# A change to a kernel

A Trainium2 kernel in raw Bass. Each change is traced through the code before it is run; then its result is given, and at the end why.

## The inputs

From the reference program:

~~~python
D_MODEL = 1024
BATCH = 1
SEQ = 512
DEPTH = 2
N_MIXERS = 2
HEAD_DIM = 64
ROPE_THETA = 10000.0
NORM_EPS = 1e-6
Q_BLOCK = 128
NSA_Q_HEADS = D_MODEL // HEAD_DIM
NSA_KV_HEADS = 4
NSA_GROUP = NSA_Q_HEADS // NSA_KV_HEADS
CMP_BLOCK = 32
CMP_STRIDE = 16
CMP_HIDDEN = 4 * HEAD_DIM
SEL_BLOCK = 64
SEL_TOPK = 8
SEL_Q_CHUNK = 32
NSA_WINDOW = 512
NSA_IN = NSA_Q_HEADS * HEAD_DIM + 6 * NSA_KV_HEADS * HEAD_DIM + 3 * NSA_Q_HEADS
SWA_Q_HEADS = D_MODEL // HEAD_DIM
SWA_KV_HEADS = 2
SWA_GROUP = SWA_Q_HEADS // SWA_KV_HEADS
SWA_WINDOW = 128
SWA_IN = SWA_Q_HEADS * HEAD_DIM + 2 * SWA_KV_HEADS * HEAD_DIM
MLP_HIDDEN = 4 * D_MODEL
DEPTH_2 = 1
N_MEM = 256
MIX_WIDTH = D_MODEL
POOL_WIDTH = MIX_WIDTH // 2
POOL_GROUPS = 4
POOL_GROUP_DIM = POOL_WIDTH // POOL_GROUPS
POOL_WINDOWS = (2, 4, 8, 16)
GLA_VALUE_WIDTH = MIX_WIDTH - POOL_WIDTH
GLA_KEY_WIDTH = GLA_VALUE_WIDTH // 2
GLA_HEADS = 4
GLA_DK = GLA_KEY_WIDTH // GLA_HEADS
GLA_DV = GLA_VALUE_WIDTH // GLA_HEADS
def setup_inputs(seed=0):
    out = dict(first_inputs(seed))
    for name, value in second_inputs(seed + 1).items():
        if name != "x":
            out[name + "_2"] = value
    return out
def setup_inputs(seed=0):
    import zlib
    import numpy as np
    out = dict(_drawn_inputs(seed))
    spreads = {}
    factors = {'nsa_phi_b1': 8.0,
     'nsa_phi_b2': 4.213,
     'swa_sinks': 4.701,
     'norm_mix_w_2': 2.809,
     'pool_scale_2': 6.114,
     'gk_b_2': 5.683,
     'gla_norm_w_2': 7.009,
     'norm_xattn_w_2': 8.0,
     'norm_mem_w_2': 8.0,
     'norm_ffn_w_2': 3.079,
     'ffn_conv_b_2': 26.8}
    for name, (base, spread) in spreads.items():
        noise = np.random.default_rng([zlib.crc32(name.encode()), seed]).standard_normal(out[name].shape)
        drawn = base * np.exp(spread * noise) if base else spread * noise
        out[name] = __import__('jax').numpy.asarray(drawn.astype(out[name].dtype))
    for name, factor in factors.items():
        out[name] = (out[name] * factor).astype(out[name].dtype)
    return out
~~~

## The kernel

This version passes the check below. Parts that the changes do not touch are left out, as marked.

~~~python
from contextlib import ExitStack
import concourse.bass as bass
import numpy as np
from concourse import mybir
F32 = mybir.dt.float32
F32R = mybir.dt.float32r
I32 = mybir.dt.int32
ALU = mybir.AluOpType
ACT = mybir.ActivationFunctionType
X = mybir.AxisListType.X
P = 128
D = 1024
S = 512
DC = D // P
SC = S // P
HD = 64
# ... lines 17 to 23 left out
RING = 4
# ... lines 25 to 29 left out
UNITS_MIX_IN = 17
# ... lines 31 to 33 left out
FF_GROUPS = (8, 8, 6)
# ... lines 35 to 39 left out
FIRST = {}
_n = 0
for _name, _count in STAGES:
    FIRST[_name] = _n
# ... lines 44 to 77 left out
class Plan:
    def __init__(self, name, before=None):
# ... lines 80 to 89 left out
        self.scored, self.expd, self.turn, self.copy = [], [], [], []
        self.s_free, self.t_free, self.nth = [], [], []
        last_s, last_t, n = {}, {}, self.nth0
        for w, (g, kind, j) in enumerate(self.works):
            cmp = kind == "cmp"
            banks = (1, 2) if cmp else sorted({self.s_bank(w, b) for _, b, _ in self.blocks})
# ... lines 96 to 124 left out
        self.after, self.values = {}, []
# ... lines 126 to 154 left out
    def pair_of(self, unit):
# ... lines 156 to 166 left out
class Count:
    def __init__(self, sem, start=0):
        self.sem, self.base, self.turn, self.per, self.inner = sem, start, None, 0, 0
    def add(self, n=1):
# ... lines 171 to 178 left out
        self.turn, self.per, self.inner = turn, per, 0
    def leave(self, turns):
        assert self.inner == self.per, f"{self.sem}: {self.inner} in a turn, not {self.per}"
        self.base += self.per * turns
        self.turn, self.inner = None, 0
# ... lines 184 to 194 left out
def build(nc, src, out):
    ctx = ExitStack()
    sb0 = (nc.sbuf_base + 63) // 64 * 64
    def at(name, kib, shape, dt=F32):
        return nc.alloc_sbuf_tensor_at(name, shape, dt, offset=sb0 + int(kib * KB))
    def sem(name):
        return ctx.enter_context(nc.semaphore(name))
    def scratch(name, shape):
        return nc.dram_tensor(name, shape, F32, kind="Internal").ap()
    ps = ctx.enter_context(nc.psum_tensor("ps", [P, 8, S], F32))
    x = at("x", 0, [P, DC, S])
    ah = at("ah", 16, [P, DC, S], F32R)
    al = at("al", 32, [P, DC, S], F32R)
# ... lines 208 to 211 left out
    rs = at("rs", 112, [P, 2, S])
    tt = at("tt", 116, [P, 3, S])
    sq = at("sq", 122, [P, 2, S])
# ... lines 215 to 219 left out
    eps = at("eps", k1 + 0.875, [P, 1])
# ... lines 221 to 224 left out
    w0 = k1 + 2.5
    assert w0 + 68 <= 207.75, w0
    def small(name):
        a, b = COL[name]
        return sm[:, a:b]
# ... lines 230 to 237 left out
    pair = at("pair", w0, [P, 4, S])
# ... lines 239 to 279 left out
    po = at("po", 48, [P, 4, S])
    go = at("go", 56, [P, 4, S])
    mq = at("mq", w0, [P, 2, S])
    mk = at("mk", w0 + 4, [P, 2, S])
    mv = at("mv", w0 + 8, [P, SC, S])
    mr = at("mr", w0 + 16, [P, 4, S])
    lo_g = at("lo_g", w0 + 24, [16, S])
    gl = at("gl", w0 + 26, [P, 2, S])
    gl2 = at("gl2", w0 + 30, [P, 2, S])
    qd = at("qd", w0 + 34, [P, 2, S])
    kd = at("kd", w0 + 38, [P, 2, S])
    ke = at("ke", w0 + 42, [P, 2, S])
    ken = at("ken", w0 + 46, [P, SC, 2 * P])
# ... lines 293 to 299 stand in the diff
    xk = at("xk", w0 + 24, [P, DC, MEM])
    xv = at("xv", w0 + 32, [P, MC, D])
    xq = at("xq", w0 + 40, [P, DC, S])
    xp = at("xp", w0 + 56, [P, 2, MEM])
    xt = at("xt", w0 + 58, [P, 2, MC, S])
    xs = at("xs", w0 + 66, [P, 16, 4])
# ... lines 306 to 310 left out
    unit_used = sem("unit_used")
    evac = sem("evac")
    v_step = sem("v_step")
# ... lines 314 to 340 left out
    gla_inv = sem("gla_inv")
    gla_spread = sem("gla_spread")
    t_made = sem("t_made")
    high_made = sem("high_made")
    a_ready = sem("a_ready")
# ... lines 346 to 392 left out
    gate_sum = sem("gate_sum")
    gate_exp = sem("gate_exp")
    cum_exp = sem("cum_exp")
    silu_made = sem("silu_made")
    pooled = sem("pooled")
# ... lines 398 to 403 stand in the diff
    gla_scores = sem("gla_scores")
    chunk_kv = sem("chunk_kv")
    states = sem("states")
    gla_out = sem("gla_out")
    gla_o = sem("gla_o")
# ... lines 409 to 416 stand in the diff
    xp_normed = sem("xp_normed")
    xp_turned = sem("xp_turned")
    xt_made = sem("xt_made")
    xo_made = sem("xo_made")
    xo_split = sem("xo_split")
    conv_silu = sem("conv_silu")
    out_ready = sem("out_ready")
    out_kept = sem("out_kept")
    TAU = 2 * float(np.pi)
    TAU1 = 6.28125
    TAU2 = float(np.float32(np.round((TAU - TAU1) * 2 ** 21) / 2 ** 21))
    TAU3 = TAU - TAU1 - TAU2
# ... lines 429 to 435 stand in the diff
    FFN_BLOCKS = (("up", 0), ("down", 0), ("up", 1), ("down", 1), ("up", 2), ("down", 2))
    HEAD_SCALE = HD ** -0.5
    MLP_BLOCKS = (("up", 0), ("down", 0), ("up", 1), ("down", 1), ("up", 2), ("down", 2), ("up", 3), ("down", 3))
    ADA_NSA, ADA_MLP = 16, 64
    ADA_WORKS = {**{w: w for w in range(8)}, **{w + 6: w for w in range(8, 16)}}
# ... lines 441 to 459 left out
    def _(sp):
# ... lines 461 to 545 left out
        for n in range(2):
            sp.wait_ge(evac, 2 + n + 1)
# ... lines 548 to 621 left out
    def _(pool):
# ... lines 623 to 625 left out
        def attention(plan):
            def scale(w):
# ... lines 628 to 664 left out
    def _(pe):
        done = [0]
# ... lines 667 to 677 left out
        def products_t(bank, slot, high, low, tokens, ready=None):
# ... lines 679 to 688 left out
        def gemm(first, count, high, low, turned=False, tokens=S, ks=DC, ready=None):
            n0 = done[0] - first
            def one(u, slot):
                n = u + n0
                bank = (slot + n0) % RING
                bank_free(n)
                pe.wait_ge(lo_done, u + 1)
                if turned:
                    mm = products_t(bank, slot, high, low, tokens, ready)
                else:
                    mm = products(ps[:, bank, 0:tokens], slot, high, low, ks=ks, ready=ready)
                mm.then_inc(unit_used, 1)
            over_units(pe, first, first + count, one)
            done[0] += count
        def gemm_pairs(first, pairs, high, low, tokens=S):
            for u in range(first, first + 2 * pairs, 2):
                n, slot = done[0], u % RING
                pe.wait_ge(lo_done, u + 2)
                for i in range(tokens // P):
                    if i % 2 == 0:
                        bank_free(n + i // 2)
                    o = ps[:, (n + i // 2) % RING, i % 2 * 256:i % 2 * 256 + 256].rearrange("p (a f) -> p a f", a=2)
                    t = slice(i * P, (i + 1) * P)
                    for k in range(DC):
                        nc.tensor.matmul(o, high[:, k, t], wh[:, slot:slot + 2, k], start=k == 0, stop=False)
                        nc.tensor.matmul(o, high[:, k, t], wl[:, slot:slot + 2, k], start=False, stop=False)
                        mm = nc.tensor.matmul(o, low[:, k, t], wh[:, slot:slot + 2, k], start=False, stop=k == DC - 1)
                mm.then_inc(unit_used, 2)
                done[0] += tokens // P // 2
        squares = [0]
        gemms_squared = [0]
        def quarters(bank, squares_of, start, stop, tokens=S):
            for j in range(tokens // P):
                mm = nc.tensor.matmul(ps[32 * j:32 * j + 32, bank, 0:P], small("ones")[:, 0:32],
                                      squares_of[:, j * P:(j + 1) * P], start=start, stop=stop)
            return mm
        def spread_out(bank, inverses, tokens=S):
            rows = tokens // 4
            for j in range(tokens // P):
                mm = nc.tensor.matmul(ps[:, bank, j * P:(j + 1) * P],
                                      small("quarter")[0:rows, j:j + 1].to_broadcast([rows, P]), inverses[0:rows, 0:P],
                                      start=True, stop=True)
            return mm
# ... lines 732 to 745 left out
        def gemm_squared(first, high, low, slot, ready=None, ks=DC, midway=None):
            for c in range(DC):
                gemm(first + c, 1, high, low, ready=ready, ks=ks)
                if c == DC - 2 and midway:
                    midway()
            q = squares[0]
            pe.wait_ge(sq_added, 6 * (gemms_squared[0] + 1))
            quarters(4 + q % 2, sqs, True, False)
            pe.wait_ge(sq_made, DC * (q + 1))
            quarters(4 + q % 2, sq[:, 1], False, True).then_inc(sq_used, DC)
            gemms_squared[0] += 1
            squares[0] += 1
            root_spread(slot)
# ... lines 759 to 763 left out
        def attention(plan):
# ... lines 765 to 774 left out
            def score(w):
# ... lines 776 to 792 left out
                for i, b, col in plan.blocks:
                    bank = plan.s_bank(w, b)
# ... lines 795 to 830 left out
            def value(unit):
                g, kind, pair = unit
                bank = 6 + plan.pair_of(unit) % 2
                if kind == "cmp":
# ... lines 835 to 837 left out
                    nc.tensor.matmul(ps[:, bank], vb[:, g, pair * P:(pair + 1) * P], ptc[:],
                                     start=False, stop=plan.is_last(unit)).then_inc(pv_made, 1)
# ... lines 840 to 846 left out
                first = kind == 0
                if first and plan.pairs + plan.pair_of(unit) >= 2:
                    pe.wait_ge(o_split, plan.pairs + plan.pair_of(unit) - 1)
# ... lines 850 to 859 left out
            for t in range(len(works) + LAG + 1):
# ... lines 861 to 869 left out
                elif t == 0:
                    pe.wait_ge(evac, done[0])
                    for i in range(SC):
                        mm = nc.tensor.transpose(ps[:, 5, i * P:(i + 1) * P], v_t[:, i * P:(i + 1) * P], small("ident"))
# ... lines 874 to 921 left out
        gemm(u, RING, ah, al, ready=(a_ready, 0))
        gemm(u + RING, 4, ah, al)
        def compress(v, kind, half):
# ... lines 925 to 934 left out
            mm.then_inc(unit_used, 2)
# ... lines 936 to 959 left out
        products(ps[:, 7], (u + 28) % RING, ah, al).then_inc(unit_used, 1)
        attention(PLAN_NSA)
        gemm_squared(FIRST["nsa_out"], ah, al, 0, ready=(o_split, 0), midway=lambda: ada_late(0))
        square_sums()
        mlp("mlp0", 0)
        square_sums()
        gemm(FIRST["swa_in"], UNITS_SWA_IN, ah, al, ready=(a_ready, A_READY["swa_in"]))
        attention(PLAN_SWA)
        gemm_squared(FIRST["swa_out"], ah, al, 0, ready=(o_split, 2 * GROUPS))
        square_sums()
# ... lines 970 to 995 stand in the diff
                mm = nc.tensor.transpose(ps[:, 4 + c, i * P:(i + 1) * P], ke[:, c, i * P:(i + 1) * P], small("ident"))
        mm.then_inc(ke_turned, 1)
        for n in range(8):
# ... lines 999 to 1008 stand in the diff
                d = 64 * (h % 2)
                b, col = kv_place(n, h // 2)
# ... lines 1011 to 1039 stand in the diff
        gemm_pairs(FIRST["kv"] + 7, 4, mh, ml, tokens=MEM)
        gemm(FIRST["kv"] + 15, 1, mh, ml, tokens=MEM)
        pe.wait_ge(evac, done[0])
        def xscore(w):
            h, i = w // SC, w % SC
            if w >= 4:
# ... lines 1046 to 1075 left out
        for what, grp in FFN_BLOCKS:
# ... lines 1077 to 1080 left out
            else:
                ready = (hid_made, 64 + sum(FF_GROUPS[:grp]))
# ... lines 1083 to 1088 left out
    def _(dve):
        v = nc.vector
        chain = Count(v_step)
        banks = [0]
        units = [0]
# ... lines 1094 to 1099 left out
        def link(ins):
            dve.wait_ge(v_step, mark(ins))
        def rms(slot, tokens=S):
# ... lines 1103 to 1105 left out
            v.reciprocal(inv, inv).then_inc(inv_made, 1)
# ... lines 1107 to 1124 left out
        def norm(src_t, gain, shift, high, low, tokens=S, root=True, after=None):
# ... lines 1126 to 1136 left out
            for c in range(DC):
                if c + 2 < DC:
                    if c:
                        dve.wait_ge(a_ready, n0 + c)
# ... lines 1141 to 1147 left out
                op.then_inc(a_ready, 1)
            normed[0] += 1
        def bank():
            b = banks[0] % RING
            banks[0] += 1
            units[0] += 1
            dve.wait_ge(unit_used, units[0])
            return ps[:, b]
        def pair_banks(tokens=S):
            units[0] += 2
            dve.wait_ge(unit_used, units[0])
# ... lines 1159 to 1161 left out
        def banks_loop(count, one, steps=0):
            with dve.Fori(0, count // RING) as it:
                chain.enter(it, steps)
                for j in range(RING):
                    dve.wait_ge(unit_used, it * RING + (units[0] + j + 1))
# ... lines 1167 to 1194 left out
        v.tensor_copy(ident_r[:], small("ident"))
# ... lines 1196 to 1245 left out
        norm(x, coef_at(0, 0), coef_at(0, 1), ah, al, root=False, after=first_shift)
# ... lines 1247 to 1293 left out
        def attention(plan):
# ... lines 1295 to 1342 left out
            def copy(w):
                g, kind, j = works[w]
                if kind == "cmp":
                    return
                n = plan.nth[w]
                for b, (engine, cols) in enumerate(plan.copies):
                    if engine != "dve":
                        continue
                    dve.wait_ge(p_turned, plan.turn[w][b])
                    if plan.nsa and b == 2 and w in ADA_TURNS:
                        dve.wait_ge(ada_sum, 2 + ADA_TURNS[w])
                        ada_read_out(2 + ADA_TURNS[w], ps[:, plan.t_bank + b, 256:264])
                    pt_free(dve, plan, n)
                    v.tensor_copy(pt[:, n % 4, b * S:b * S + cols], ps[:, plan.t_bank + b, 0:cols]).then_inc(pt_dve, 1)
# ... lines 1357 to 1360 left out
            for t in range(len(works) + LAG + 3):
                def last():
# ... lines 1363 to 1383 left out
        def squared_out(one, meanwhile=None):
            for c in range(DC):
                one(c).then_inc(evac, 1)
# ... lines 1387 to 1414 left out
        def mlp(layer):
            hid = [32 * layer]
            for b, (what, grp) in enumerate(MLP_BLOCKS):
                def up(c):
                    k = hid[0]
                    t = rs[:, k % 2]
                    v.tensor_scalar(t, bank(), 0.0, None, ALU.max).then_inc(evac, 1)
                    dve.wait_ge(evac, banks[0])
                    v.tensor_tensor(t, t, t, ALU.mult).then_inc(hid_sq, 1)
                    dve.wait_ge(hid_high, k + 1)
                    v.tensor_tensor(hl[:, c], t, hh[:, c].bitcast(F32), ALU.subtract).then_inc(hid_made, 1)
                    hid[0] += 1
                def down(c):
                    if grp == 0:
                        v.tensor_copy(y[:, c], bank()).then_inc(evac, 1)
                    else:
                        v.tensor_tensor(y[:, c], bank(), y[:, c], ALU.add).then_inc(evac, 1)
# ... lines 1432 to 1446 left out
        for n in range(2):
            v.tensor_copy(vtmp[:, n], bank()).then_inc(evac, 1)
        def compressed(kind):
            dve.wait_ge(unit_used, units[0])
# ... lines 1451 to 1457 left out
        def branch_values(branch):
            for half, b in enumerate(pair_banks()):
                op = v.tensor_copy(vv[:, branch, 2 * half:2 * half + 2], b.rearrange("p (i f) -> p i f", i=2))
                op.then_inc(evac, 1)
# ... lines 1462 to 1488 left out
        v.tensor_tensor(kc_l[:], kc_f[:], kc_h[:].bitcast(F32), ALU.subtract).then_inc(comp_ready, 1)
        units[0] += 1
        dve.wait_ge(unit_used, units[0])
# ... lines 1492 to 1509 left out
        v.tensor_copy(v_t[:], bank()).then_inc(evac, 1)
# ... lines 1511 to 1513 left out
        norm(x, coef_at(1, 3), coef_at(1, 4), ah, al)
        mlp(1)
        add_y(1, 5)
        norm(x, small_at("norm_mix"), None, ah, al)
        def out_bank(o, rows=P, cols=S, scale=None):
# ... lines 1519 to 1536 stand in the diff
                d = 1 << k
                link(v.tensor_copy(tt[:, here, 0:d], have[:, 0:d]))
# ... lines 1539 to 1595 stand in the diff
                b, col = kv_place(n, c)
                op = v.scalar_tensor_tensor(out=stt[:, n + 1, c], in0=stt[:, n, c], scalar=dec[:, c, n:n + 1],
                                            in1=ps[:, b, col:col + P], op0=ALU.mult, op1=ALU.add)
            if n < 6:
# ... lines 1600 to 1626 stand in the diff
        norm(x, small_at("norm_xattn"), None, ah, al)
        for c in range(DC):
            out_bank(xq[:, c])
        norm(me, small_at("norm_mem"), None, mh, ml, MEM)
        for c in range(DC - 1):
            out_bank(xk[:, c], cols=MEM)
        for c in range(4):
            for b in pair_banks(MEM):
                v.tensor_copy(xv[:, :, c * 256:(c + 1) * 256], b.rearrange("p (i f) -> p i f", i=MC)).then_inc(evac, 1)
        out_bank(xk[:, DC - 1], cols=MEM)
# ... lines 1637 to 1640 left out
        def xsplit(h):
            for e in range(2):
                dve.wait_ge(xo_made, 2 * h + e + 1)
                link(v.tensor_copy(ah[:, 2 * h + e], ps[:, 6 + e]))
                v.tensor_tensor(al[:, 2 * h + e], ps[:, 6 + e], ah[:, 2 * h + e].bitcast(F32),
                                ALU.subtract).then_inc(xo_split, 1)
# ... lines 1647 to 1659 left out
        def taps(o, bk, c):
# ... lines 1661 to 1664 left out
            v.scalar_tensor_tensor(out=o[:, 2:S], in0=bk[:, 0:S - 2], scalar=cw[:, 0, c], in1=o[:, 2:S],
                                   op0=ALU.mult, op1=ALU.add).then_inc(evac, 1)
        c0 = 0
        for what, grp in FFN_BLOCKS:
            if what == "up":
                n = FF_GROUPS[grp]
                turns = n // 2
                with dve.Fori(0, turns) as it:
                    chain.enter(it, 12)
                    for j in range(RING):
                        dve.wait_ge(unit_used, it * RING + (units[0] + j + 1))
# ... lines 1676 to 1678 left out
                        if j % 2:
                            dve.wait_ge(conv_silu, it * 2 + (c0 + j // 2 + 1))
                            dve.wait_ge(evac, it * RING + (banks[0] + j + 1))
# ... lines 1682 to 1685 left out
                            v.tensor_tensor(hl[:, bass.ds(k, 1)], uc[:, j // 2, 1:2], hid_h.bitcast(F32),
                                            ALU.subtract).then_inc(hid_made, 1)
# ... lines 1688 to 1691 left out
            else:
                def down(i, j, bk):
                    b4 = (banks[0] + j) % RING
                    xc = x[:, bass.ds(i, 1)]
                    v.tensor_tensor(xc, ps[:, b4:b4 + 1], xc, ALU.add).then_inc(evac, 1)
# ... lines 1697 to 1706 left out
    def _(act):
# ... lines 1708 to 1714 left out
        def link(ins):
            ins.then_inc(a_step, 1)
            act.wait_ge(a_step, chain.add())
        def highs(first, last):
            def high(u, slot):
                act.wait_ge(raw_in[slot], (u // RING + 1) * 16 if isinstance(u, int) else (u - slot) * 4 + 16)
                if not isinstance(u, int) or u >= RING:
                    act.wait_ge(unit_used, u - (RING - 1))
                a.copy(wh[:, slot], raw[:, slot]).then_inc(hi_done, 1)
            over_units(act, first, min(last, UNITS), high)
        def squares(chunk, wait, tokens=S, count=DC, added=None):
            for c in range(count):
# ... lines 1727 to 1731 left out
                a.activation(sq[:, squared[0] % 2, 0:tokens], chunk[:, c], ACT.Square).then_inc(sq_made, 1)
# ... lines 1733 to 1741 left out
        def root(slot, tokens=S):
            act.wait_ge(sq_used, squared[0])
            rows = tokens // 4
            a.activation(rs[0:rows, slot, 0:P], ps[0:rows, 4 + stds[0] % 2, 0:P], ACT.Sqrt, bias=eps[0:rows],
                         scale=1.0 / D).then_inc(std_made, 1)
# ... lines 1747 to 1768 left out
        def rotated(index, made_of, query=False):
# ... lines 1770 to 1773 left out
            a.activation(rot_high_of(index), made_of[:, 0:4:2], ACT.Copy,
                         scale=HEAD_SCALE if query else 1.0).then_inc(rot_high, 1)
        def token_highs(kind, half):
# ... lines 1777 to 1779 left out
            for j in range(DC * half, DC * half + DC):
                a.activation(xb_h[kind][:, j].rearrange("p (g n) -> p g n", g=4),
                             x2[:, kind, :, 2 * j:2 * j + 16 * NCMP - 15:16], ACT.Identity,
                             bias=small("pe")[:, 16 * kind + j:16 * kind + j + 1]).then_inc(xb_high, 1)
# ... lines 1784 to 1792 left out
        rotated(2, pair, query=True)
# ... lines 1794 to 1796 left out
        rotated(3, pair, query=True)
        token_highs(1, 1)
        highs(20, 22)
        rotated(4, pair, query=True)
        highs(22, 26)
        rotated(5, pair, query=True)
# ... lines 1803 to 1808 left out
        a.activation(gates[:, :, 0:48], ps[:, 5, 0:SC * HD].rearrange("p (i f) -> p i f", i=SC)[:, :, 0:48], ACT.Exp,
                     scale=-1.0).then_inc(gate_power, 1)
        def attention(plan):
            works = plan.works
            def exponentials(w):
                g, kind, j = works[w]
                if kind == "cmp":
                    act.wait_ge(cmp_centred, g + 1)
                    a.activation(prc[:], prc[:], ACT.Exp).then_inc(p_made, 1)
# ... lines 1818 to 1823 left out
                for c, (i, b, col) in enumerate(plan.blocks):
# ... lines 1825 to 1827 left out
                    a.activation(pr[:, n % 3, b * S + col:b * S + col + width], ps[:, plan.s_bank(w, b), col:col + width],
                                 ACT.Exp, bias=shift[:, i:i + 1], accum_out=st[:, 1, s, i:i + 1]).then_inc(p_made, 1)
                if not plan.nsa:
                    a.activation(st[:, 4, s], shift, ACT.Exp, bias=small("sinks")[:, 4 * g + j:4 * g + j + 1]).then_inc(p_made, 1)
            def copy(w):
                g, kind, j = works[w]
                if kind == "cmp":
                    act.wait_ge(p_turned, plan.turn[w][2])
                    if g:
                        act.wait_ge(pv_made, plan.valued((g - 1, "cmp", 1)))
                    a.copy(ptc[:], ps[:, plan.t_bank + 2]).then_inc(pt_act, 1)
                    return
                n = plan.nth[w]
                for b, (engine, cols) in enumerate(plan.copies):
                    if engine != "act":
                        continue
                    act.wait_ge(p_turned, plan.turn[w][b])
                    pt_free(act, plan, n)
                    a.copy(pt[:, n % 4, b * S:b * S + cols], ps[:, plan.t_bank + b, 0:cols]).then_inc(pt_act, 1)
            def high(unit):
                c = plan.pair_of(unit)
                act.wait_ge(pv_made, plan.valued(unit))
                a.copy(ah[:, c], ps[:, 6 + c % 2]).then_inc(o_high, 1)
# ... lines 1851 to 1858 left out
        def mlp(name, b0, hid0):
            u = FIRST[name]
            hid = hid0
            for b, (what, grp) in enumerate(MLP_BLOCKS):
                if what == "up":
                    for c in range(DC):
                        highs(u + RING + c, u + RING + c + 1)
                        act.wait_ge(hid_sq, hid + 1)
                        a.copy(hh[:, c], rs[:, hid % 2]).then_inc(hid_high, 1)
# ... lines 1868 to 1902 left out
        root(1)
        highs_of_norm(ah, coef_at(1, 4))
        mlp("mlp1", n, 32)
        n += 64
        root(0)
# ... lines 1908 to 1948 stand in the diff
        highs_of_norm(ah)
        highs(FIRST["xq"] + RING, FIRST["kv"] + RING)
        squares(me, (x_in, lambda c: 32), tokens=MEM)
        root(1, MEM)
        highs_of_norm(mh, tokens=MEM)
        highs(FIRST["kv"] + RING, FIRST["xo"] + RING)
# ... lines 1955 to 1977 left out
        for what, grp in FFN_BLOCKS:
# ... lines 1979 to 1987 left out
            for c in range(size):
                highs(u + RING + 2 * c, u + RING + 2 * c + 2)
                act.wait_ge(evac, n + 2 * c + 1)
                o = uc[:, c % 2, 0]
                a.activation(o, o, ACT.Silu).then_inc(conv_silu, 1)
# ... lines 1993 to 1996 left out
def unit_tiles(w, order=None):
    rows, cols = w.shape
    w = np.pad(w, ((0, -rows % D), (0, -cols % P)))
    t = w.reshape(w.shape[0] // D, DC, P, w.shape[1] // P, P).transpose(3, 0, 2, 1, 4)
    return t.reshape(t.shape[0], t.shape[1], P, D)
# ... lines 2002 to 2004 left out
def flat(t):
    return t.reshape(-1, P, D)
# ... lines 2007 to 2014 left out
def lay_out(i):
    w = i["nsa_w_in"][0]
    q, kc, vc, ks, vs, kw, vw, g = np.split(w, [1024 + 256 * n for n in range(7)], axis=1)
    units = [flat(unit_tiles(np.concatenate([halves(kc, 4), vc, halves(q, HEADS), halves(ks, 4), halves(kw, 4),
                                             vs, vw, g], axis=1)))]
    for kind in range(2):
        units.append(flat(unit_tiles(i["nsa_phi_w1"][0, kind])))
    units.append(flat(unit_tiles(i["nsa_w_out"][0])))
    units += mlp_units(i["mlp_w_up"][0], i["mlp_w_down"][0])
    q, k, v = np.split(i["swa_w_in"][0], [1024, 1152], axis=1)
    k4 = np.repeat(k.reshape(D, 2, HD), 2, axis=1).reshape(D, 4 * HD)
    units.append(flat(unit_tiles(np.concatenate([halves(q, HEADS), halves(k4, 4), v], axis=1))))
    units.append(flat(unit_tiles(i["swa_w_out"][0])))
# ... lines 2028 to 2034 stand in the diff
    units.append(np.concatenate([kv[:7], kv[8:], kv[7:8]]))
    units.append(flat(unit_tiles(i["xattn_wo_2"][0])))
    up = unit_tiles(i["ffn_w_up_2"][0]).reshape(2, FF_CHUNKS, P, D).transpose(1, 0, 2, 3)
    down = i["ffn_w_down_2"][0]
    for what, n in (("u", 0), ("u", 1), ("d", 0), ("u", 2), ("d", 1), ("d", 2)):
        a, b = sum(FF_GROUPS[:n]), sum(FF_GROUPS[:n + 1])
        units.append(flat(up[a:b]) if what == "u" else flat(unit_tiles(down[a * P:b * P])))
    units = np.concatenate(units)
# ... lines 2043 to 2051 left out
    parts = dict(
# ... lines 2053 to 2063 left out
        gla_norm=by_chunk(i["gla_norm_w_2"]), conv_w=by_chunk(cw), conv_b=by_chunk(i["ffn_conv_b_2"]),
        pool_w=i["pool_w_2"][0].transpose(1, 0, 2).reshape(P, 4 * P),
# ... lines 2066 to 2072 left out
    return dict(units=units, small=table, ada=ada, xT=xt, memT=mem,
                pos=np.broadcast_to(i["positions"], (P, S)))
# ... lines 2075 to 2089 left out
~~~

## The check

Each version is built for the chip and then run in the instruction-level simulator with its race detector on. The run must end, and the outputs must be finite and agree with the reference within bounds. A version can fail by a data race, a semaphore race, a deadlock, NaN or inf, wrong values, a read of memory that it has not written, or a refusal by the build. The simulator fills memory that was never written with NaN and refuses most reads of bytes that still belong to an earlier tile. The race detector takes semaphore waits and drains, with what follows from them, as order. Queue order serves between TensorE's matmuls and transposes, except in the row-tile case below; on another engine it does not order a compute instruction's write after an earlier compute instruction's read, whatever the distance. It also counts as data races, when nothing orders them, two engines on one PSUM bank and 32-partition quadrant, reads included; two matmuls from different row tiles of one tiling mode into one bank and quadrant; and two Pool instructions in which different Q7 cores both read or both write the same 16 partitions, the cores being counted from each operand's start partition. A wait on an engine's compute instruction covers its earlier compute instructions. Most reads of SBUF or PSUM bytes last written under another tensor's name are refused, padding included.

## Change 1, to the kernel above

~~~diff
--- before.py
+++ after.py
@@ -293,7 +293,12 @@
     stt = at("stt", w0 + 50, [P, 8, 2, P])
     sct = at("sct", w0 + 58, [P, 2, 4, 2, HD])
     dec = at("dec", w0 + 62, [P, 2, 8])
-    pd = at("pd", w0 + 62.5, [P, S])
+    pd = at("pd", w0 + 62.5, [P, 2, S])
+    pick = at("pick", w0 + 66.5, [P, 63])
+    gend = at("gend", w0 + 66.75, [P, 2, 8])
+    gsq = at("gsq", w0 + 26, [P, 4, S])
+    oh = at("oh", w0, [P, DC, S], F32R)
+    ol = at("ol", w0 + 38, [P, DC, S], F32R)
     me = at("me", w0, [P, DC, MEM])
     mh = at("mh", w0 + 8, [P, DC, MEM], F32R)
     ml = at("ml", w0 + 16, [P, DC, MEM], F32R)
@@ -398,6 +403,9 @@
     pool_mixed = sem("pool_mixed")
     pool_read = sem("pool_read")
     pool_high = sem("pool_high")
+    sct_read = sem("sct_read")
+    head_made = sem("head_made")
+    head_high = sem("head_high")
     decays = sem("decays")
     ke_turned = sem("ke_turned")
     ken_made = sem("ken_made")
@@ -409,8 +417,6 @@
     gla_sq = sem("gla_sq")
     gla_ss = sem("gla_ss")
     gla_std = sem("gla_std")
-    gla_used = sem("gla_used")
-    mix_ready = sem("mix_ready")
     xs_made = sem("xs_made")
     xn_made = sem("xn_made")
     xp_made = sem("xp_made")
@@ -429,7 +435,7 @@
     ROUND = 1.5 * 2 ** 23
     PI_IN = float(np.nextafter(np.float32(np.pi), np.float32(0)))
     def kv_place(n, pair):
-        return (2, 3, 6, 7)[2 * (n % 2) + n // 4], n // 2 % 2 * 256 + pair * P
+        return 4 + 2 * (n % 2) + n // 4, n // 2 % 2 * 256 + pair * P
     A_READY = {k: DC * i for i, k in enumerate(("nsa_in", "mlp0", "swa_in", "mlp1", "mix_in", "xq", "mem", "ffn"))}
     Q_SLOT = (2, 3, 0, 1)
     BANKS_MIX_OUT = FIRST["xq"] - 9
@@ -970,26 +976,20 @@
         mlp("mlp1", 32)
         square_sums()
         u = FIRST["mix_in"]
-        gemm(u, 7, ah, al, ready=(a_ready, A_READY["mix_in"]))
-        pe.wait_ge(evac, done[0] - 6)
+        gemm(u, 2, ah, al, ready=(a_ready, A_READY["mix_in"]))
+        pe.wait_ge(evac, done[0] - 1)
         for c in range(2):
             mm = nc.tensor.matmul(ps[:, 6 + c], small("gk_w2")[0:16, c * P:(c + 1) * P], lo_g[:], start=True, stop=True)
         mm.then_inc(gate_sum, 1)
-        gemm(u + 7, 2, ah, al)
-        def pool_mix(g):
-            pe.wait_ge(pooled, g + 1)
-            if g >= 2:
-                pe.wait_ge(pool_read, g - 1)
-            nc.tensor.matmul(ps[:, 4 + g % 2], small("pool_w")[:, g * P:(g + 1) * P], pd[:],
+        gemm(u + 2, 1, ah, al)
+        def pool_mix(g, bank):
+            pe.wait_ge(pooled, 4 - g)
+            nc.tensor.matmul(ps[:, bank], small("pool_w")[:, g * P:(g + 1) * P], pd[:, g % 2],
                              start=True, stop=True).then_inc(pool_mixed, 1)
-        for g in range(3):
-            gemm(u + 9 + g, 1, ah, al)
-            pool_mix(g)
-        gemm_pairs(u + 12, 1, ah, al)
-        pool_mix(3)
-        gemm_pairs(u + 14, 1, ah, al)
-        gemm(u + 16, 1, ah, al)
-        pe.wait_ge(evac, done[0])
+        pool_mix(3, 4)
+        gemm(u + 3, 3, ah, al)
+        gemm_pairs(u + 6, 1, ah, al)
+        gemm_pairs(u + 8, 1, ah, al)
         pe.wait_ge(decays, 1)
         for c in range(2):
             for i in range(SC):
@@ -999,10 +999,13 @@
             for h in range(4):
                 r, a = slice(64 * (h % 2), 64 * (h % 2) + 64), 64 * (n % 2)
                 col = (n // 2) * P + h // 2 * HD
-                mm = nc.tensor.matmul(ps[a:a + 64, h % 2, col:col + 64], kd[r, h // 2, 64 * n:64 * n + 64],
+                mm = nc.tensor.matmul(ps[a:a + 64, 6 + h % 2, col:col + 64], kd[r, h // 2, 64 * n:64 * n + 64],
                                       qd[r, h // 2, 64 * n:64 * n + 64], start=True, stop=True)
         mm.then_inc(gla_scores, 1)
+        pool_bank = {2: done[0] % RING}
+        gemm(u + 10, 1, ah, al)
         pe.wait_ge(ken_made, 1)
+        pe.wait_ge(sct_read, 1)
         for n in range(7):
             for h in range(4):
                 t = slice(64 * (n % 2), 64 * (n % 2) + 64)
@@ -1011,29 +1014,45 @@
                 mm = nc.tensor.matmul(ps[d:d + 64, b, col:col + P], ken[t, n // 2, h * HD:(h + 1) * HD],
                                       mv[t, n // 2, h * P:(h + 1) * P], start=True, stop=True)
         mm.then_inc(chunk_kv, 1)
-        pe.wait_ge(states, 1)
-        for h in range(4):
+        def head_out(h):
             r = slice(64 * (h % 2), 64 * (h % 2) + 64)
             for n in range(8):
                 t, col = slice(64 * (n % 2), 64 * (n % 2) + 64), h % 2 * 256 + n // 2 * 64
-                nc.tensor.matmul(ps[:, 2 * (n % 2) + h // 2, col:col + 64], mv[t, n // 2, h * P:(h + 1) * P],
+                nc.tensor.matmul(ps[:, 4 + n % 2, col:col + 64], mv[t, n // 2, h * P:(h + 1) * P],
                                  sct[t, h % 2, n // 2, h // 2], start=True, stop=True)
-                mm = nc.tensor.matmul(ps[:, 4 + 2 * (h % 2) + h // 2, 64 * n:64 * n + 64], stt[r, n, h // 2],
+                mm = nc.tensor.matmul(ps[:, 6 + h % 2, 64 * n:64 * n + 64], stt[r, n, h // 2],
                                       qd[r, h // 2, 64 * n:64 * n + 64], start=True, stop=True)
-            mm.then_inc(gla_out, 1)
-        pe.wait_ge(gla_o, 4)
-        def head_spread(h):
-            pe.wait_ge(gla_inv, h + 1)
-            spread_out(6 + h % 2, rs[:, h % 2]).then_inc(gla_spread, 1)
+            return mm
+        pool_bank[1] = done[0] % RING
+        gemm(u + 11, 1, ah, al)
+        pe.wait_ge(states, 1)
+        head_out(0)
+        head_out(1).then_inc(gla_out, 1)
+        pool_mix(2, pool_bank[2])
+        pool_bank[0] = done[0] % RING
+        gemm(u + 12, 1, ah, al)
+        pe.wait_ge(gla_o, 2)
+        head_out(2)
+        head_out(3).then_inc(gla_out, 1)
+        pool_mix(1, pool_bank[1])
+        gemm(u + 13, 1, ah, al)
+        pool_mix(0, pool_bank[0])
+        pe.wait_ge(gla_sq, 4)
         for h in range(4):
-            pe.wait_ge(gla_sq, h + 1)
-            if h >= 2:
-                pe.wait_ge(gla_used, h - 1)
-            quarters(4 + h % 2, sq[:, h % 2], True, True).then_inc(gla_ss, 1)
-            if h:
-                head_spread(h - 1)
-        head_spread(3)
-        gemm_squared(FIRST["mix_out"], ah, al, 1, ready=(mix_ready, 0))
+            for j in range(SC):
+                mm = nc.tensor.matmul(ps[32 * j:32 * j + 32, 4, 0:P], pick[:, 31 - h:63 - h], gsq[:, h, j * P:(j + 1) * P],
+                                      start=h == 0, stop=h == 3)
+        mm.then_inc(gla_ss, 1)
+        gemm(u + 14, 1, ah, al)
+        pe.wait_ge(gla_inv, 1)
+        for h in range(4):
+            for j in range(SC):
+                at_row = small("ident")[:, 32 * j + h:32 * j + h + 1].to_broadcast([P, P])
+                mm = nc.tensor.matmul(ps[:, 4 + h, j * P:(j + 1) * P], at_row, rs[:, 0, 0:P], start=True, stop=True)
+            mm.then_inc(gla_spread, 1)
+        gemm(u + 15, 2, ah, al)
+        pe.wait_ge(evac, done[0] - 4)
+        gemm_squared(FIRST["mix_out"], oh, ol, 1, ready=(evac, done[0] - 8))
         gemm(FIRST["xq"], 8, ah, al, ready=(a_ready, A_READY["xq"]))
         square_sums(MEM)
         gemm(FIRST["kv"], 7, mh, ml, tokens=MEM, ready=(a_ready, A_READY["mem"]))
@@ -1519,18 +1538,16 @@
             b = bank()[0:rows, 0:cols]
             (v.tensor_copy(o, b) if scale is None else v.tensor_scalar(o, b, scale, None, ALU.mult)).then_inc(evac, 1)
         out_bank(lo_g[:], rows=16)
-        for c in range(4):
-            out_bank(po[:, c])
-        for c in range(2):
-            out_bank(mq[:, c], scale=HD ** -0.5)
+        out_bank(po[:, 3])
+        v.memset(stt[:, 0], 0.0)
+        link(v.memset(pick[:], 0.0))
+        v.memset(pick[:, 31:32], 1.0)
         dve.wait_ge(gate_sum, 1)
         for c in range(2):
             link(v.tensor_scalar(qd[:, c], ps[:, 6 + c], small("gk_b")[:, c:c + 1], None, ALU.add))
             v.scalar_tensor_tensor(out=gl2[:, c], in0=qd[:, c], scalar=-1.0, in1=qd[:, c], op0=ALU.mult,
                                    op1=ALU.min).then_inc(gate_exp, 1)
             v.tensor_scalar(gl[:, c], qd[:, c], 0.0, None, ALU.min)
-        for c in range(2):
-            out_bank(mk[:, c])
         def pool(g):
             have, here = po[:, g], 0
             for k in range(g + 1):
@@ -1539,57 +1556,58 @@
                 link(v.tensor_tensor(tt[:, here, d:S], have[:, d:S], have[:, 0:S - d], ALU.add))
                 have, here = tt[:, here], 1 - here
             link(v.tensor_tensor(tt[:, here, 0:16], have[:, 0:16], small("invcnt")[:, 16 * g:16 * g + 16], ALU.mult))
-            v.tensor_tensor(pd[:, 0:16], tt[:, here, 0:16], po[:, g, 0:16], ALU.subtract)
-            v.scalar_tensor_tensor(out=pd[:, 16:S], in0=have[:, 16:S], scalar=1.0 / (2 << g), in1=po[:, g, 16:S],
+            v.tensor_tensor(pd[:, g % 2, 0:16], tt[:, here, 0:16], po[:, g, 0:16], ALU.subtract)
+            v.scalar_tensor_tensor(out=pd[:, g % 2, 16:S], in0=have[:, 16:S], scalar=1.0 / (2 << g), in1=po[:, g, 16:S],
                                    op0=ALU.mult, op1=ALU.subtract).then_inc(pooled, 1)
-        def pool_out(g):
-            dve.wait_ge(pool_mixed, g + 1)
-            v.tensor_scalar(po[:, g], ps[:, 4 + g % 2], small("pool_scale")[:, g:g + 1], None, ALU.mult).then_inc(pool_read, 1)
-        pool(0)
-        for g in range(3):
-            out_bank(mr[:, g])
-            pool_out(g)
-            pool(g + 1)
+        def pool_low(g, b):
+            dve.wait_ge(pool_high, 4 - g)
+            return v.scalar_tensor_tensor(out=ol[:, g], in0=b, scalar=small("pool_scale")[:, g:g + 1],
+                                          in1=oh[:, g].bitcast(F32), op0=ALU.mult, op1=ALU.subtract)
+        pool(3)
+        out_bank(mk[:, 0])
+        dve.wait_ge(pool_mixed, 1)
+        v.tensor_scalar(po[:, 3], ps[:, 4], small("pool_scale")[:, 3:4], None, ALU.mult).then_inc(pool_read, 1)
+        out_bank(mk[:, 1])
         dve.wait_ge(gate_made, 3)
         link(v.tensor_tensor(gl[:], gl[:], gl2[:], ALU.subtract))
-        link(v.tensor_scalar(gl[:], gl[:], 1 / 16.0, None, ALU.mult))
         def values(c):
             for half, b in enumerate(pair_banks()):
                 v.tensor_copy(mv[:, 2 * half:2 * half + 2, c * 256:(c + 1) * 256],
                               b.rearrange("p (i f) -> p i f", i=2)).then_inc(evac, 1)
         have, there = gl, gl2
         for k in range(6):
-            if k == 2:
-                values(0)
+            if k in (1, 4):
+                out_bank(mq[:, k // 4], scale=HD ** -0.5)
             d = 1 << k
             a, b = (z[:].rearrange("p c (n t) -> p (c n) t", t=64) for z in (have, there))
             v.tensor_copy(b[:, :, 0:d], a[:, :, 0:d])
             op = v.tensor_tensor(b[:, :, d:64], a[:, :, d:64], a[:, :, 0:64 - d], ALU.add)
-            if k < 5:
-                link(op)
-            else:
-                op.then_inc(gate_exp, 1)
+            link(op)
             have, there = there, have
-        pool_out(3)
-        values(1)
-        out_bank(mr[:, 3])
+        v.tensor_scalar(gend[:], gl[:].rearrange("p c (n t) -> p c n t", t=64)[:, :, :, 63], 1 / 16.0, None,
+                        ALU.mult).then_inc(gate_exp, 1)
+        values(0)
         dve.wait_ge(cum_exp, 1)
         v.tensor_tensor(qd[:], qd[:], mq[:], ALU.mult)
         v.tensor_tensor(kd[:], kd[:], mk[:], ALU.mult)
         v.tensor_tensor(ke[:], ke[:], mk[:], ALU.mult).then_inc(decays, 1)
+        values(1)
         dve.wait_ge(ke_turned, 1)
         for c in range(2):
             op = v.tensor_copy(ken[:, :, c * P:(c + 1) * P], ps[:, 4 + c].rearrange("p (i d) -> p i d", i=SC))
         op.then_inc(ken_made, 1)
-        dve.wait_ge(pool_high, 1)
-        v.tensor_tensor(al[:, 0:4], po[:], ah[:, 0:4].bitcast(F32), ALU.subtract).then_inc(mix_ready, 4)
         dve.wait_ge(gla_scores, 1)
-        link(v.tensor_scalar(sct[:].rearrange("p a n b t -> p a (n b t)"), ps[:, 0:2], 3e38, -3e38, ALU.min, ALU.max))
+        v.tensor_scalar(sct[:].rearrange("p a n b t -> p a (n b t)"), ps[:, 6:8], 3e38, -3e38,
+                        ALU.min, ALU.max).then_inc(sct_read, 1)
+        pb = {2: bank()}
+        link(v.tensor_copy(po[:, 2], pb[2]))
+        dve.wait_ge(sct_read, 1)
         for h in range(2):
             for b in range(2):
                 v.tensor_tensor(sct[:, h, :, b], sct[:, h, :, b],
                                 small("tri")[:, None, :].to_broadcast([P, 4, HD]), ALU.mult)
-        link(v.memset(stt[:, 0], 0.0))
+        dve.wait_ge(pool_high, 1)
+        v.tensor_tensor(ol[:, 3], po[:, 3], oh[:, 3].bitcast(F32), ALU.subtract)
         dve.wait_ge(chunk_kv, 1)
         for n in range(7):
             for c in range(2):
@@ -1600,27 +1618,47 @@
                 link(op)
             else:
                 op.then_inc(states, 1)
+        def heads_out(pair_of):
+            dve.wait_ge(gla_out, pair_of + 1)
+            for h in (2 * pair_of, 2 * pair_of + 1):
+                link(v.tensor_copy(go[:, h], ps[:, 6 + h % 2]))
+                for odd in range(2):
+                    o = go[:, h].rearrange("p (n a t) -> p a n t", a=2, t=64)[:, odd]
+                    inner = ps[:, 4 + odd, h % 2 * 256:h % 2 * 256 + 256].rearrange("p (n t) -> p n t", t=64)
+                    op = v.tensor_tensor(o, inner, o, ALU.add)
+                op.then_inc(gla_o, 1)
+        pool(2)
+        pb[1] = bank()
+        link(v.tensor_copy(po[:, 1], pb[1]))
+        heads_out(0)
+        dve.wait_ge(pool_mixed, 1)
+        pool(1)
+        pool_low(2, pb[2]).then_inc(evac, 1)
+        pb[0] = bank()
+        link(v.tensor_copy(po[:, 0], pb[0]))
+        dve.wait_ge(pool_mixed, 2)
+        pool(0)
+        heads_out(1)
+        pool_low(1, pb[1]).then_inc(evac, 1)
+        pool_low(0, pb[0]).then_inc(evac, 1)
+        dve.wait_ge(gla_std, 1)
+        v.reciprocal(rs[:, 0, 0:P], rs[:, 0, 0:P]).then_inc(gla_inv, 1)
         for h in range(4):
-            dve.wait_ge(gla_out, h // 2 * 2 + 2)
-            link(v.tensor_copy(go[:, h], ps[:, 4 + 2 * (h % 2) + h // 2]))
-            for odd in range(2):
-                o = go[:, h].rearrange("p (n a t) -> p a n t", a=2, t=64)[:, odd]
-                inner = ps[:, 2 * odd + h // 2, h % 2 * 256:h % 2 * 256 + 256].rearrange("p (n t) -> p n t", t=64)
-                op = v.tensor_tensor(o, inner, o, ALU.add)
-            op.then_inc(gla_o, 1)
+            dve.wait_ge(gla_spread, h + 1)
+            op = v.scalar_tensor_tensor(out=go[:, h], in0=go[:, h], scalar=small("gla_norm"), in1=ps[:, 4 + h],
+                                        op0=ALU.mult, op1=ALU.mult)
+        link(op)
+        def head_low(h):
+            dve.wait_ge(head_high, h + 1)
+            v.tensor_tensor(ol[:, 4 + h], go[:, h], oh[:, 4 + h].bitcast(F32), ALU.subtract).then_inc(evac, 1)
         for h in range(4):
-            dve.wait_ge(gla_std, h + 1)
-            v.reciprocal(rs[:, h % 2, 0:P], rs[:, h % 2, 0:P]).then_inc(gla_inv, 1)
-            dve.wait_ge(gla_spread, h + 1)
-            op = v.tensor_tensor(tt[:, 0], go[:, h], ps[:, 6 + h % 2], ALU.mult)
-            op.then_inc(gla_used, 1)
-            dve.wait_ge(gla_used, h + 1)
-            if h == 0:
-                dve.wait_ge(silu_made, 4)
-            link(v.scalar_tensor_tensor(out=tt[:, 1], in0=tt[:, 0], scalar=small("gla_norm"), in1=mr[:, h],
-                                        op0=ALU.mult, op1=ALU.mult))
-            link(v.tensor_copy(ah[:, 4 + h], tt[:, 1]))
-            v.tensor_tensor(al[:, 4 + h], tt[:, 1], ah[:, 4 + h].bitcast(F32), ALU.subtract).then_inc(mix_ready, 1)
+            dve.wait_ge(silu_made, h + 1)
+            v.tensor_tensor(go[:, h], go[:, h], mr[:, h], ALU.mult).then_inc(head_made, 1)
+            if h:
+                head_low(h - 1)
+        head_low(3)
+        banks[0] += 4
+        units[0] += 4
         def add_out():
             squared_out(lambda c: v.tensor_tensor(x[:, c], bank(), x[:, c], ALU.add))
         add_out()
@@ -1908,41 +1946,64 @@
         squares(x, (x_new, 3 * DC))
         root(1)
         highs_of_norm(ah)
-        highs(FIRST["mix_in"] + RING, FIRST["mix_in"] + 9 + RING)
+        def used(first, last):
+            highs(FIRST["mix_in"] + first + RING, FIRST["mix_in"] + last + 1 + RING)
+        def bank_of(unit):
+            return ps[:, (n + unit) % RING]
+        def pool_highs(g, b):
+            act.wait_ge(pool_mixed, 4 - g)
+            a.activation(oh[:, g], b, ACT.Copy, scale=small("pool_scale")[:, g:g + 1]).then_inc(pool_high, 1)
+        def head_square(h):
+            act.wait_ge(gla_o, h + 1)
+            a.activation(gsq[:, h], go[:, h], ACT.Square).then_inc(gla_sq, 1)
+        def head_silu(h):
+            act.wait_ge(unit_used, FIRST["mix_in"] + 14 + h)
+            a.activation(mr[:, h], bank_of(13 + h), ACT.Silu).then_inc(silu_made, 1)
+        def head_highs(h):
+            act.wait_ge(head_made, h + 1)
+            a.copy(oh[:, 4 + h], go[:, h]).then_inc(head_high, 1)
+        used(0, 2)
         act.wait_ge(gate_exp, 2)
         link(a.activation(gl2[:], gl2[:], ACT.Exp))
         a.activation(gl2[:], gl2[:], ACT.Ln, bias=one).then_inc(gate_made, 2)
-        highs(FIRST["mix_in"] + 9 + RING, FIRST["mix_out"] + RING)
-        n += UNITS_MIX_IN
+        used(3, 5)
         act.wait_ge(gate_exp, 3)
-        a.activation(qd[:], gl[:], ACT.Exp)
-        a.activation(kd[:], gl[:], ACT.Exp, scale=-1.0)
+        a.activation(qd[:], gl[:], ACT.Exp, scale=1 / 16.0)
+        a.activation(kd[:], gl[:], ACT.Exp, scale=-1 / 16.0)
         g5 = gl[:].rearrange("p c (n t) -> p c n t", t=64)
-        a.activation(dec[:], g5[:, :, :, 63], ACT.Exp)
+        a.activation(dec[:], g5[:, :, :, 63], ACT.Exp, scale=1 / 16.0)
         for c in range(2):
             for m in range(8):
                 op = a.activation(ke[:, c, 64 * m:64 * m + 64], gl[:, c, 64 * m:64 * m + 64], ACT.Exp,
-                                  bias=gl[:, c, 64 * m + 63:64 * m + 64], scale=-1.0)
+                                  bias=gend[:, c, m:m + 1], scale=-1 / 16.0)
         op.then_inc(cum_exp, 1)
-        act.wait_ge(evac, n)
-        act.wait_ge(pool_read, 4)
-        a.copy(ah[:, 0:4], po[:]).then_inc(pool_high, 1)
-        a.activation(mr[:], mr[:], ACT.Silu).then_inc(silu_made, 4)
-        def head_square(h):
-            act.wait_ge(gla_o, h + 1)
-            if h >= 2:
-                act.wait_ge(gla_ss, h - 1)
-            a.activation(sq[:, h % 2], go[:, h], ACT.Square).then_inc(gla_sq, 1)
-        def head_root(h):
-            act.wait_ge(gla_ss, h + 1)
-            if h >= 2:
-                act.wait_ge(gla_used, h - 1)
-            a.activation(rs[:, h % 2, 0:P], ps[:, 4 + h % 2, 0:P], ACT.Sqrt, bias=eps[:], scale=1.0 / P).then_inc(gla_std, 1)
+        used(6, 9)
+        act.wait_ge(decays, 1)
+        act.wait_ge(pool_read, 1)
+        a.copy(oh[:, 3], po[:, 3]).then_inc(pool_high, 1)
+        used(10, 11)
+        pool_highs(2, bank_of(10))
         head_square(0)
-        for h in range(4):
-            if h < 3:
-                head_square(h + 1)
-            head_root(h)
+        head_square(1)
+        used(12, 12)
+        pool_highs(1, bank_of(11))
+        head_square(2)
+        head_square(3)
+        used(13, 13)
+        pool_highs(0, bank_of(12))
+        act.wait_ge(gla_ss, 1)
+        a.activation(rs[:, 0, 0:P], ps[:, 4, 0:P], ACT.Sqrt, bias=eps[:], scale=1.0 / P).then_inc(gla_std, 1)
+        head_silu(0)
+        used(14, 14)
+        head_silu(1)
+        used(15, 15)
+        head_silu(2)
+        for h in range(3):
+            head_highs(h)
+        used(16, 16)
+        head_silu(3)
+        head_highs(3)
+        n += UNITS_MIX_IN
         highs_and_squares(FIRST["mix_out"], x, n)
         n += 8
         root(1)
@@ -2028,7 +2089,8 @@
     units += mlp_units(i["mlp_w_up"][1], i["mlp_w_down"][1])
     p, q, k, v, g, r = np.split(i["w_in_2"][0], [512, 768, 1024, 1536, 1552], axis=1)
     g = np.pad(g, ((0, 0), (0, P - g.shape[1])))
-    units.append(flat(unit_tiles(np.concatenate([g, p, q, k, r[:, :384], v, r[:, 384:]], axis=1))))
+    p = [p[:, P * n:P * n + P] for n in range(4)]
+    units.append(flat(unit_tiles(np.concatenate([g, p[3], k, q, v, p[2], p[1], p[0], r], axis=1))))
     units.append(flat(unit_tiles(i["w_out_2"][0])))
     units.append(flat(unit_tiles(i["xattn_wq_2"][0])))
     kv = flat(unit_tiles(i["xattn_wkv_2"][0]))
~~~

### Trace

1. Hunks in order.
 - Allocations: `pd` doubles; `pick`, `gend`, `gsq`, `oh`, `ol` are new.
 - Semaphores: `sct_read`, `head_made`, `head_high` come; `gla_used`, `mix_ready` go.
 - `kv_place` moves to banks 4 to 7.
 - PE: new unit order, scores in 6/7, heads in pairs, pool products in banks 4 and the ring, one square sum through `pick`, mix_out from `oh`/`ol`.
 - DVE: pools run 3,2,1,0, `gend` is made, evacuations of p and r are deferred.
 - ACT: 1/16 moves into scales, SiLU and pool highs read PSUM.
 - `lay_out`: columns become g, p3, k, q, v, p2, p1, p0, r.

2. Space, as offsets from w0. `pd` is 4 KiB, 62.5 to 66.5. `pick` is 252 bytes and ends at about 66.746. `gend` is 64 bytes at 66.75 and ends at 66.8125. The end is below 68, which the assert covers.

3. Aliases. `oh[:,0:2]` lies on mq, `oh[:,2:4]` on mk, `oh[:,4:8]` on mv. `ol[:,0:2]` lies on kd, `ol[:,2:4]` on ke, `ol[:,4:6]` on ken, `ol[:,6:8]` on stt 0 to 3. `gsq` lies on gl and gl2.
 - Can `oh[:,3]` be written while mk is read? ACT waits `decays` 1, set after the three products. This also covers mq.
 - `ol[:,3]` follows `ke_turned`. `ol[:,1]` and `ol[:,0]` follow `gla_scores`, the last kd read.
 - Head chunks of `oh` and `ol` come after DVE waited `gla_out` 2, so mv, ken and stt reads have ended; ACT inherits that through `head_made`.
 - `gsq` is written after `gla_o`, long after `cum_exp` and the scan.

4. Columns and counts. Relative units: g 0, p3 1, k 2-3, q 4-5, v 6-9, p2 10, p1 11, p0 12, r 13-16. DVE takes lo_g, po3, mk0, mk1, mq0, mq1, then four value banks, then three pool banks, plus `banks[0] += 4`: 17. `evac` gets 6+4+3+4 = 17. PE counts 6+2+2+1+1+1+1+1+2 = 17. The pairs moved from u+12 and u+14 to u+6 and u+8: the slot residues mod 4 swap, so both remain valid starts for `slot:slot+2` given the old ones.

5. Ring reuse with deferred evacuation. Unit 13 needs evac 10, the last value bank. Unit 14 reuses unit 10's bank and needs evac 11, `pool_low(2)`. Unit 15 needs 12, unit 16 needs 13. The first mix_out unit reuses unit 13's bank and needs 14, `head_low(0)`, which follows `silu_made` 1. No reader is overtaken.

6. Ring bank overwritten by the pool product: does `pool_mix(2, pool_bank[2])` race with the copy to po2? The copy is linked before `pool(2)`, and PE waits `pooled` 2. ACT reads after `pool_mixed` 2, DVE after `pool_high` 2. The same chain holds at 3 and 4. `pd[:,1]` is reused by pool 1 after `pool_mixed` 1, `pd[:,0]` by pool 0 after 2. Rewriting po3 follows `pool_mixed` 1, hence the last pool read.

7. Banks 4 to 7.
 - Gate sums in 6/7 are read before `decays`; the scores come after it.
 - The transposes into 4/5 come after `decays`, hence after the bank 4 read by `pool_read`.
 - Chunk products need `ken_made` (4/5) and `sct_read` (6/7). They go to 4/5 for even n, 6/7 for odd n, so each row tile keeps its own banks.
 - Scores split by h%2 as the row tile, banks 6/7.
 - In `head_out`, inner products split by n%2 over 4/5, state products by h%2 over 6/7. Heads 2 and 3 wait `gla_o` 2.
 The Trainium skill's PSUM page says different row tiles may not write one bank and quadrant together; none do here without a wait between.

8. Square sum. `pick[:,31-h:63-h]` has its one at column h: h=0 gives 31:63, h=3 gives 28:60, column 31 at index 3. Row 32j+h collects head h; other rows get zeros. The h=0 matmuls start each quadrant once, and the accumulations then add; the skill's PSUM page makes the zero region one bank by the written quadrants, so four j values do not disturb each other. All 128 rows are written, and eps keeps the zero rows finite after the reciprocal. The spread picks row 32j+h by an ident column, into bank 4+h, after `gla_inv`; bank 4's Sqrt read has ended by then.

9. Deadlock walk. `used(0,2)` readies units 4-6 and `used(3,5)` units 7-9. After `cum_exp`, `used(6,9)` readies 10-13, needing only units 6-9, which PE runs before `decays`. `used(10,11)` needs unit 11, issued by PE after `chunk_kv`; DVE's `pool_high` 1 comes from before that ACT call. PE then waits `states`, runs heads 0/1, and `pooled` 2 follows on DVE. `used(12,12)`, `pool_mixed` 3 and `gla_o` 4 advance without a cycle. `gla_ss` needs `gla_sq` 4, which ACT issued earlier. At the end, ACT runs `head_highs` 0 to 2 before SiLU 3: `head_made` 3 needs `silu_made` 3 and `head_high` 1, both available. Units 15 and 16 need evac 12 and 13, already given. No cycle appears.

10. DVE same-engine order. The skill's VectorE page says a read after a write needs a wait. `sct` is read after its own `sct_read`; the last scan step is linked before `gend`; the memset of stt is covered by the link on the pick memset. `go` rescaling is linked before the SiLU product, and `head_low` inherits completion through ACT. Rescaling `go` over the squares' reads is covered by `gla_std`.

11. Arithmetic. gl stays unscaled; Exp uses 1/16, and `gend` carries 1/16 for the bias of ke, so the exponent equals the former one. The ready base for mix_out is relative 9: k=0 asks 10, k=3 asks 13, k=7 asks 17, matching `head_low(3)`; PE additionally waits 13 for all pool chunks.

12. Legality: ACT.Copy with a [P,1] scale from PSUM. The skill's ScalarE page allows pointer scales and PSUM operands; builder treatment for Copy in particular is not printed.

13. `me` shares w0 to w0+8 with `oh[:,0:4]`, which PE now reads throughout mix_out. The load's wait is in left-out SP lines, unchanged by the diff; `BANKS_MIX_OUT` exists there for some such bound. The printed lines show no failure.

14. Forecast: a pass. The riskiest printed access is the pool product written back into an occupied ring bank, closed by `pe.wait_ge(pooled, 4 - g)` after a linked copy, and by delayed `evac`. Residual risk lies with the unseen `me` load, then with the Copy scale operand.

Verdict before the run: it passes the check (chance of passing: 77 in 100).

### Result

The version passed the check.

## Why change 1 passed

A near version failed with a data race:

~~~text
PsumBankConflict: PSUM bank conflict (core 0): PE WRITE(ps) and the earlier DVE READ(ps) both use PSUM bank 4, partitions 0-31, and nothing orders them: the earlier instruction is DVE instruction #1236 and engine PE is only synchronized with DVE instructions through #1231.
Prior Instruction I-15802 : DVE TensorTensor wait:S[v_step]>=169 out=[dt.float32@go_114_set+1536:[[2048, 128], [128, 4], [1, 64]]] in=[dt.float32@ps_set+2304:[[4096, 128], [1, 256]], dt.float32@go_114_set+1536:[[2048, 128], [128, 4], [1, 64]]] op=AluOpType.add 
[cut]
~~~

From that version to this one:

~~~diff
--- before.py
+++ after.py
@@ -1038,6 +1038,6 @@
         gemm(u + 13, 1, ah, al)
         pool_mix(0, pool_bank[0])
+        pe.wait_ge(gla_sq, 4)
         for h in range(4):
-            pe.wait_ge(gla_sq, h + 1)
             for j in range(SC):
                 mm = nc.tensor.matmul(ps[32 * j:32 * j + 32, 4, 0:P], pick[:, 31 - h:63 - h], gsq[:, h, j * P:(j + 1) * P],
~~~

The tightest place is PSUM bank 4. In `head_out`, `ps[:, 4 + n % 2, ...]` puts the even-chunk products of all four heads there, and DVE's `heads_out(1)` still reads them when PE reaches the square sums, which write `ps[32 * j:32 * j + 32, 4, 0:P]`. PE's last wait tied to DVE before that is for `pool_mix(0, ...)`, and `pool(0)` comes before `heads_out(1)`.

The hoisted `pe.wait_ge(gla_sq, 4)` closes it. ACT raises `gla_sq` to 4 only after `act.wait_ge(gla_o, h + 1)` with h = 3, and that increment sits on DVE's last add for head 3. A wait on it covers the earlier adds, so all reads of banks 4 to 7 are over. That also protects the later spread into banks 4 to 7.

In the near version, `pe.wait_ge(gla_sq, h + 1)` let the h = 0 matmuls start after head 0's square. The message names the pair: the DVE add at `ps_set+2304` is bank 4 plus 256 columns, and `go_114_set+1536` is head 3, even chunks. PE was synchronized only through #1231, the read being #1236.

The deciding rule is the check's and the PSUM skill page's: two engines on one bank and quadrant need an order, even at different columns.

The trace in hindsight. The forecast was right. The pass was reached without closing its tightest risk. Step 7 followed banks 4 to 7 up to heads 2 and 3. Step 8 took up bank 4 again but tested only "bank 4's Sqrt read has ended by then", and never DVE's reads in `heads_out(1)`. Step 9 named `gla_sq` 4 for deadlock alone. Step 14 put the riskiest access in the ring banks. Step 13 rested on left-out SP lines, step 5 on the left-out body of `bank_free`, step 11 on the left-out use of `ready`, and step 12 left the builder's treatment open. The pass settles these doubts for the build and simulator; on a chip they are not run.

To carry over. When a reduction over several heads is moved into a PSUM bank that held their products, check that the wait before its first write covers the last head's reads of that bank, since waits placed inside the loop come too late for the first matmul.
